# A change to a kernel

A Trainium2 kernel in Tile. Each change is traced through the code before it is run; then its result is given, and at the end why.

## The inputs

From the reference program:

~~~python
D_MODEL = 2048
BATCH = 1
SEQ = 256
DEPTH = 1
CHUNK = 64
Q_BLOCK = 128
ROPE_THETA = 10000.0
NORM_EPS = 1e-6
N_HEADS = 16
N_KV_HEADS = 4
HEAD_DIM = 128
ATTN_WIDTH = N_HEADS * HEAD_DIM
KV_WIDTH = N_KV_HEADS * HEAD_DIM
TOPK_MAX = 256
N_IDX_HEADS = 16
IDX_DIM = 64
SSM_EXPAND = 2
SSM_WIDTH = SSM_EXPAND * D_MODEL
SSM_HEAD_DIM = 64
SSM_HEADS = SSM_WIDTH // SSM_HEAD_DIM
SSM_GROUPS = 8
SSM_STATE = 128
CONV_WIDTH = 4
CONV_CH = SSM_WIDTH + 2 * SSM_GROUPS * SSM_STATE
D_FF = -(-8 * D_MODEL // (3 * 256)) * 256
IN_SIZES = (ATTN_WIDTH, KV_WIDTH, KV_WIDTH, N_IDX_HEADS * IDX_DIM, IDX_DIM, N_IDX_HEADS, SSM_WIDTH, CONV_CH, SSM_HEADS)
IN_COLS = sum(IN_SIZES)
kernel_name = 'hybrid_dsa_ssd_block'
_drawn_inputs = setup_inputs
def setup_inputs(seed: int = 0) -> dict:
    key = jax.random.key(seed)
    ks = jax.random.split(key, 20)
    f32 = jnp.float32
    L = DEPTH
    def nrm(k, shape, fan_in):
        return jax.random.normal(k, shape, f32) * (fan_in ** -0.5)
    def gain(k, shape):
        return 1.0 + 0.02 * jax.random.normal(k, shape, f32)
    dt0 = jnp.exp(jax.random.uniform(ks[8], (L, SSM_HEADS), f32, minval=math.log(1e-3), maxval=math.log(1e-1)))
    return {
        'x': jax.random.normal(ks[0], (BATCH, SEQ, D_MODEL), f32),
        'w_in': nrm(ks[1], (L, D_MODEL, IN_COLS), D_MODEL),
        'w_gate': nrm(ks[2], (L, D_MODEL, 2 * D_MODEL), D_MODEL),
        'w_attn_branch': nrm(ks[3], (L, ATTN_WIDTH, D_MODEL), ATTN_WIDTH),
        'w_ssm_branch': nrm(ks[4], (L, SSM_WIDTH, D_MODEL), SSM_WIDTH),
        'w_out': nrm(ks[5], (L, D_MODEL, D_MODEL), D_MODEL),
        'conv_w': nrm(ks[6], (L, CONV_WIDTH, CONV_CH), CONV_WIDTH),
        'conv_b': 0.02 * jax.random.normal(ks[7], (L, CONV_CH), f32),
        'dt_bias': dt0 + jnp.log(-jnp.expm1(-dt0)),
        'a_log': jnp.log(jax.random.uniform(ks[9], (L, SSM_HEADS), f32, minval=1.0, maxval=16.0)),
        'd_skip': 1.0 + 0.1 * jax.random.normal(ks[10], (L, SSM_HEADS), f32),
        'g_ssm_norm': gain(ks[11], (L, SSM_WIDTH)),
        'g_mix': gain(ks[12], (L, D_MODEL)),
        'g_ffn': gain(ks[13], (L, D_MODEL)),
        'w_ffn_in': nrm(ks[14], (L, D_MODEL, 2 * D_FF), D_MODEL),
        'w_ffn_out': nrm(ks[15], (L, D_FF, D_MODEL), D_FF),
        'g_final': gain(ks[16], (D_MODEL,)),
    }
def setup_inputs(seed=0):
    import zlib
    import numpy as np
    out = dict(_drawn_inputs(seed))
    spreads = {}
    factors = {'conv_b': 3.793, 'g_ssm_norm': 5.338, 'g_ffn': 4.174, 'g_final': 2.904}
    for name, (base, spread) in spreads.items():
        noise = np.random.default_rng([zlib.crc32(name.encode()), seed]).standard_normal(out[name].shape)
        drawn = base * np.exp(spread * noise) if base else spread * noise
        out[name] = __import__('jax').numpy.asarray(drawn.astype(out[name].dtype))
    for name, factor in factors.items():
        out[name] = (out[name] * factor).astype(out[name].dtype)
    return out
~~~

## The kernel

This version passes the check below. Parts that the changes do not touch are left out, as marked.

~~~python
import math
from contextlib import ExitStack, nullcontext
import concourse.bass as bass
import concourse.tile as tile
from concourse import mybir
from concourse._compat import with_exitstack
F32 = mybir.dt.float32
F32R = mybir.dt.float32r
AF = mybir.ActivationFunctionType
ALU = mybir.AluOpType
AX = mybir.AxisListType
P = 128
S = 256
T = S // P
D = 2048
KT = D // P
HD = 128
NH = 16
NKV = 4
NIDX = 16
IDX = 64
TOPK = 64
W_SSM = 4096
GROUPS = 8
SH = 64
HPG = SH // GROUPS
DFF = 5632
NPAIR = DFF // 512
EPS = 1e-6
NEG_VIS = -3.0e38
NEG_SEL = -3.4028e38
NEG_BIAS = -1.0e30
PAIR_GROUPS = ((0, 4, (1, 1, 1, 0)), (4, 8, (1, 1, 1, 0)), (8, 11, None))
QUADS = (1, 1, 1, 0)
MIXES = (
    ((0, 0, 0, 0), ()),
    ((1, 1, 0, 0), ((2, 0), (2, 1), (0, 0), (1, 0), (0, 1), (1, 1), (3, 0), (3, 1))),
    ((1, 1, 1, 0), ((3, 0), (3, 1), (0, 0), (1, 0), (2, 0), (0, 1), (1, 1), (2, 1))),
    ((1, 1, 1, 0), ((3, 0), (3, 1), (0, 1), (0, 0), (1, 0), (2, 0), (1, 1), (2, 1))),
)
START = 4
THREE = (10,)
FOUR = (16,)
NHL = 5
AHEAD = 60
PLAIN = 2
def mix_of(block):
    return MIXES[0 if block < PLAIN else 2 if block in THREE else 3 if block in FOUR else 1]
BANK, FREES, LATER = range(3)
C_GM = 0
C_CW = 16
C_CB = 208
C_GF = 256
C_GS = 272
C_DS = 304
C_N = 336
K_ID = 0
K_TRI = 128
K_T = 256
K_CA = 256
K_SA = 384
K_CI = 512
K_SI = 576
K_V0 = 640
K_V1 = 768
K_N = 1024
@with_exitstack
def hybrid_block(ctx, tc, xt, x, consts, cols, heads, gfin, w_a, w_i, w_m, w_g, w_ab, w_sb, w_o, w_f1, w_f2, out):
    nc = tc.nc
    cp = ctx.enter_context(tc.tile_pool(name="cp", bufs=1))
    wraw = ctx.enter_context(tc.tile_pool(name="wraw", bufs=3))
    whi = ctx.enter_context(tc.tile_pool(name="whi", bufs=NHL))
    wlo = ctx.enter_context(tc.tile_pool(name="wlo", bufs=NHL))
    big = ctx.enter_context(tc.tile_pool(name="big", bufs=11))
    mid = ctx.enter_context(tc.tile_pool(name="mid", bufs=8))
    ev = ctx.enter_context(tc.tile_pool(name="ev", bufs=4))
    sm = ctx.enter_context(tc.tile_pool(name="sm", bufs=2))
    smx_ctx = ctx.enter_context(ExitStack())
    smx = smx_ctx.enter_context(tc.tile_pool(name="smx", bufs=2))
    dp = ctx.enter_context(tc.tile_pool(name="dp", bufs=1, space=bass.MemoryType.DRAM))
    uop = smx_ctx.enter_context(tc.tile_pool(name="uop", bufs=1))
    pctx = ctx.enter_context(ExitStack())
    mm = pctx.enter_context(tc.tile_pool(name="mm", bufs=4, space=bass.MemoryType.PSUM))
    trp = pctx.enter_context(tc.tile_pool(name="trp", bufs=4, space=bass.MemoryType.PSUM))
    uid = [0]
    def nm(s):
        uid[0] += 1
        return f"{s}_{uid[0]}"
    def big_t(shape, dt=F32, name="b"):
        return big.tile(shape, dt, tag="s8", name=nm(name))
    def mid_t(shape, dt=F32, name="m"):
        return mid.tile(shape, dt, tag="s4", name=nm(name))
    def ev_t(shape, name):
        return ev.tile(shape, F32, tag="ev", name=nm(name))
    def tr_t(shape, name="tr"):
        return trp.tile(shape, F32, tag="tr", name=nm(name))
    def sd_t(shape, name="sd"):
        return trp.tile(shape, F32, tag="tr", name=nm(name))
    PRE = 3000
    hi_ops = []
    xt_sb = [big_t([P, 8, S], name="xt") for _ in range(2)]
    def load_xt(k0, k1):
        i = k0 // 8
        nc.sync.dma_start(xt_sb[i][:, k0 % 8 : k0 % 8 + k1 - k0, :], xt[:, k0:k1, :])
    kc = cp.tile([P, K_T], F32, name="kc")
    tabs = mid_t([P, K_N - K_T], name="tabs")
    colp = cp.tile([P, C_N], F32, name="colp")
    headp = cp.tile([SH, 2], F32, name="headp")
    ident = kc[:, K_ID : K_ID + P]
    tri = kc[:, K_TRI : K_TRI + P]
    neg_half = cp.tile([P, T], F32, name="neg_half")
    nc.gpsimd.memset(neg_half, -0.5)
    nc.scalar.activation(cp.tile([P, T], F32, name="early"), neg_half, AF.Copy)
    def ccol(base, i):
        return colp[:, base + i : base + i + 1]
    def rstd_of(ssq, n, name, eng=nc.gpsimd):
        w = ssq.shape[1]
        v = sm.tile([P, w], F32, tag="rv", name=nm("rv"))
        eng.tensor_scalar(v, ssq, 1.0 / n, EPS, ALU.mult, ALU.add)
        r = sm.tile([P, w], F32, tag=name, name=nm(name))
        nc.gpsimd.tensor_tensor(r, v, neg_half[:, :w], ALU.pow)
        q = sm.tile([P, w], F32, tag="rq", name=nm("rq"))
# ... lines 123 to 131 left out
    def hl_tiles():
        return whi.tile([P, 1024], F32R, tag="hi", name=nm("hi")), wlo.tile([P, 1024], F32R, tag="lo", name=nm("lo"))
    def gemm(w, first, N, nk, lhs, before=None, late=0):
        ps = [mm.tile([P, 512], F32, tag="mm", name=nm("mm")) if before is None else tr_t([P, 512], "mm") for _ in range(T)]
        held = []
        def one(t, kt, rh, rl):
            lh, ll = lhs(kt, t)
            o = ps[t][:, :N]
            nc.tensor.matmul(o, lh, rh, start=(kt == 0), stop=False)
            nc.tensor.matmul(o, lh, rl, start=False, stop=False)
            nc.tensor.matmul(o, ll, rh, start=False, stop=(kt == nk - 1))
        kt = 0
        for c in range(nk // 4):
            if before is not None:
                before(c)
            with tc.high_priority(PRE):
                raw = wraw.tile([P, 4, 512], F32, tag="raw", name=nm("raw"))
                rawf = raw.rearrange("p k n -> p (k n)")
                if before is None or c > 0:
                    nc.sync.dma_start(rawf[:, : 4 * N], w[first + c])
                else:
                    for q in range(2):
                        first_load = nc.sync.dma_start(rawf[:, q * N : (q + 1) * N], w[first][:, q * N : (q + 1) * N])
            if before is not None and c == 0:
                with tc.issue_after(first_load.ins):
                    before(0, 1)
                    with tc.high_priority(PRE):
                        nc.sync.dma_start(rawf[:, 2 * N : 4 * N], w[first][:, 2 * N : 4 * N])
            for h in range(2):
                src = rawf[:, 2 * h * N : 2 * (h + 1) * N]
                with tc.high_priority(PRE):
                    if nk - late <= kt < nk - 8:
                        hi, lo = mid_t([P, 1024], F32R, name="hi"), mid_t([P, 1024], F32R, name="lo")
                    else:
                        hi, lo = hl_tiles()
                    step = N if before is not None and kt == 0 else 2 * N
                    for q in range(0, 2 * N, step):
                        o = slice(q, q + step)
                        hi_ops.append(nc.scalar.activation(hi[:, o], src[:, o], AF.Copy))
                        nc.vector.tensor_tensor(lo[:, o], src[:, o], hi[:, o].bitcast(F32), ALU.subtract)
                for k in range(2):
                    rh = hi[:, k * N : (k + 1) * N]
                    rl = lo[:, k * N : (k + 1) * N]
                    for t in range(T):
                        if t > 0 and kt >= nk - late:
                            held.append((t, kt, rh, rl))
                        else:
                            one(t, kt, rh, rl)
                    kt += 1
        for a in held:
            one(*a)
        return ps
    def split(dst_hi, dst_lo, src, g=None):
        if g is None:
            nc.scalar.activation(dst_hi, src, AF.Copy)
            nc.vector.tensor_tensor(dst_lo, src, dst_hi.bitcast(F32), ALU.subtract)
        else:
            nc.scalar.activation(dst_hi, src, AF.Copy, scale=g)
            nc.vector.scalar_tensor_tensor(dst_lo, src, g, dst_hi.bitcast(F32), ALU.mult, ALU.subtract)
    def trans_split(src, dst_hi, dst_lo, gbase=None):
        for h in range(2):
            tp = tr_t([P, 2, S])
            for c in range(2):
                for t in range(T):
                    o = (2 * h + c) * P
                    nc.tensor.transpose(tp[:, c, t * P : (t + 1) * P], src(t, o), ident)
            if gbase is None:
                split(dst_hi[:, 2 * h : 2 * h + 2, :], dst_lo[:, 2 * h : 2 * h + 2, :], tp)
            else:
                for c in range(2):
                    k = 2 * h + c
                    split(dst_hi[:, k, :], dst_lo[:, k, :], tp[:, c, :], colp[:, gbase + k : gbase + k + 1])
    ua = [big_t([P, 2, 8, P], F32R, name="ua") for _ in range(4)]
    def xt_of(k):
        return xt_sb[k // 8][:, k % 8, :]
# ... lines 207 to 219 left out
    def lhs_u(k, t):
        q, j = divmod(k, 4)
        return ua[q][:, 0, 2 * j + t, :], ua[q][:, 1, 2 * j + t, :]
    def lhs_of(hi, lo):
        def f(k, t):
            i, j = divmod(k, 8)
            return hi[i][:, j, t * P : (t + 1) * P], lo[i][:, j, t * P : (t + 1) * P]
        return f
    def lhs_quads(tiles):
        def f(k, t):
            a = tiles[k // 4]
            return a[:, 0, k % 4, t * P : (t + 1) * P], a[:, 1, k % 4, t * P : (t + 1) * P]
        return f
    wzf = smx.tile([P, 512], F32, tag="rtmp", name="wz")[:, :256]
# ... lines 234 to 244 left out
    onec = cp.tile([P, 1], F32, name="onec")
    nc.gpsimd.memset(onec, 1.0)
    rstd = cp.tile([P, T], F32, name="rstd")
    def rs(t):
        return rstd[:, t : t + 1]
    rope = smx.tile([P, 384], F32, tag="rope", bufs=1, name="rope")
    def rope_apply(dst, src, t, nh, half):
# ... lines 252 to 254 left out
        tmp = smx.tile([P, 512], F32, tag="rtmp", name=nm("rtmp"))
# ... lines 256 to 265 left out
        nc.vector.tensor_tensor(tv[:, :, 1, :], sv[:, :, 0, :], sb_, ALU.mult)
        nc.vector.tensor_tensor(dv[:, :, 0, :], dv[:, :, 0, :], tv[:, :, 0, :], ALU.subtract)
        nc.vector.tensor_tensor(dv[:, :, 1, :], dv[:, :, 1, :], tv[:, :, 1, :], ALU.add)
    widx = smx.tile([P, T, NIDX], F32, tag="widx", bufs=1, name="widx")
    dcols = cp.tile([P, 4, SH], F32, name="dcols")
    acum_d = dp.tile([SH, 384], F32, name="acum_d")
    kbd_h = mid_t([P, 2, S], F32R, name="kbdh")
    kbd_l = mid_t([P, 2, S], F32R, name="kbdl")
    isc = [cp.tile([P, P * (t + 1)], F32, name=f"isc{t}") for t in range(T)]
    inits = [tabs[:, K_V0 - K_T : K_V0 - K_T + P], tabs[:, K_V1 - K_T : K_V1 - K_T + S]]
    seen = [False] * T
    def operand_sums(f):
        sub = lambda o, a, b: nc.vector.tensor_tensor(o, a, b, ALU.subtract)
        nc.vector.tensor_tensor(f[:, 4, :], f[:, 1, :], f[:, 3, :], ALU.add)
        sub(f[:, 5, :], f[:, 4, :], f[:, 0, :])
        sub(f[:, 6, :], f[:, 2, :], f[:, 5, :])
        sub(f[:, 7, :], f[:, 0, :], f[:, 1, :])
    us = uop.tile([P, 2, 2, 3, P], F32R, name="us")
    us = [us[:, 0], us[:, 1]]
    uf = []
    for q in range(2):
        f = big_t([P, 8, P], name="uf")
        uf.append(f)
        for k in range(2):
            o = f[:, 2 * k : 2 * k + 2, :].rearrange("p t n -> p (t n)")
            nc.scalar.activation(o, xt_of(4 * q + k), AF.Copy, scale=ccol(C_GM, 4 * q + k))
        operand_sums(f)
        split(us[q][:, 0], us[q][:, 1], f[:, 4:7, :])
    manual = ctx.enter_context(ExitStack())
    manual.enter_context(tc.manual_schedule(engines={mybir.EngineType.PE, mybir.EngineType.Activation}))
    clock, events, count = [0], [], [0]
    sevens, closing = [False], [False]
    def plan_step(job, n):
        n, kind = n if isinstance(n, tuple) else (n, BANK)
        count[0] += 1
        events.append((clock[0] + n, count[0], kind, job))
    def advance(job):
        try:
            plan_step(job, next(job["steps"]))
        except StopIteration:
            job["done"] = True
    def job_of(steps):
        job = {"steps": steps, "done": False}
        advance(job)
        return job
    def finish(job, till=lambda: False):
        while not job["done"] and not till():
            events[:] = [e for e in events if e[3] is not job]
            advance(job)
    def tick(n):
        clock[0] += n
        flush()
        pump()
        fired = False
        for e in sorted(events, key=lambda e: e[:2]):
            if e[0] > clock[0] or e not in events or e[2] != FREES and sevens[0] or e[2] == BANK and (fired or closing[0]):
                continue
            events.remove(e)
            fired = fired or e[2] == BANK
            advance(e[3])
    chunks = []
    def mixed_chunks(w, first, N, mix):
        return [(w, first + 2 * q + part, N, bool(mix[0][q] and part == 0)) for q, part in mix[1]]
    for i in range(2 + GROUPS + 1 + NKV):
        chunks += [(w_m, 8 * i + c, 512, False) for c in range(8)] if i < PLAIN else mixed_chunks(w_m, 8 * i, 512, mix_of(i))
        if i == 2:
            chunks += mixed_chunks(w_i, 0, 384, MIXES[1])
        if 3 <= i <= 2 + GROUPS:
            chunks += [(w_sb, 4 * (i - 3) + c, 512, False) for c in range(4)]
    for i in range(2):
        chunks += mixed_chunks(w_g, 8 * i, 512, mix_of(15 + i))
    ready = {}
    room = [NHL]
    lows = []
    newest = [None]
    def flush():
        for f in lows:
            f()
        lows.clear()
    def feed():
        raws = []
        def load(n):
            w, i, N, _ = chunks[n]
            raw = wraw.tile([P, 4, 512], F32, tag="raw", name=nm("raw")).rearrange("p k n -> p (k n)")
            with tc.high_priority(PRE):
                nc.sync.dma_start(raw[:, : 4 * N], w[i])
            raws.append(raw)
        load(0)
        load(1)
        for n, (w, i, N, seven) in enumerate(chunks):
            raw = raws.pop(0)
            b = ready[n] = {}
            def part(src, *keys):
                w = src.shape[1]
                hi, lo = (v[:, :w] for v in hl_tiles())
                nc.scalar.activation(hi, src, AF.Copy)
                flush()
                def low():
                    newest[0] = nc.vector.tensor_tensor(lo, src, hi.bitcast(F32), ALU.subtract).ins
                lows.append(low)
                u = w // len(keys)
                for j, k in enumerate(keys):
                    b[k] = hi[:, j * u : (j + 1) * u], lo[:, j * u : (j + 1) * u]
            def ask():
                while room[0] == 0:
                    yield
                room[0] -= 1
            tile_of = lambda j, m=1: raw[:, j * N : (j + m) * N]
            if seven:
                yield from ask()
                flush()
                ta, tb = (mid_t([P, 1024], name="ts")[:, : 2 * N] for _ in range(2))
                nc.vector.tensor_tensor(ta, tile_of(2, 2), tile_of(1, 2), ALU.subtract)
                part(tile_of(0, 2), 0, 1)
                if n + 2 < len(chunks):
                    load(n + 2)
                yield from ask()
                part(ta, 4, 5)
                nc.vector.tensor_tensor(tb[:, :N], tile_of(3), ta[:, :N], ALU.subtract)
                nc.vector.tensor_tensor(tb[:, N:], tile_of(0), tb[:, :N], ALU.subtract)
                yield from ask()
                part(tb, 6, 7)
                yield from ask()
                part(tile_of(3), 3)
            else:
                for k in range(2):
                    yield from ask()
                    part(tile_of(2 * k, 2), k)
                    if k == 0 and n + 2 < len(chunks):
                        load(n + 2)
    feeder = feed()
    def pump():
        next(feeder, None)
    at = [0]
    def operand(n, key):
        if key not in ready.get(n, ()):
            pump()
        flush()
        return ready[n][key]
    def give():
        room[0] += 1
        pump()
    def products(ps, left, alloc, a, uses):
        begun = set()
        for c, b in uses:
            if c not in ps:
                ps[c] = alloc(c)
                begun.add(c)
        for x, part in ((a[0], 0), (a[0], 1), (a[1], 0)):
            for c, b in uses:
                left[c] -= 1
                nc.tensor.matmul(ps[c], x, b[part], start=c in begun, stop=left[c] == 0)
                begun.discard(c)
    def plain_chunk(ps, left, alloc, a_of, n, cuts, edge, done=None, close=False):
        steps = [(k, t) for k in range(2) for t in range(T)]
        if edge:
            steps.sort(key=lambda u: u[1])
        for k, t in steps:
            hi, lo = operand(n, k)
            products(ps, left, alloc, a_of(k, t), [((t, i), (hi[:, o : o + m], lo[:, o : o + m])) for i, (o, m) in enumerate(cuts)])
            if t == T - 1:
                give()
            if done is not None and k == 1:
                done(t)
            closing[0] = close and (k, t) >= (0, 1)
            tick(6)
        closing[0] = False
    def bank(n):
        return lambda c: mm.tile([P, 512], F32, tag="mm", name=nm("mm"))[:, :n]
    def plain(nk, N, lhs, done):
        ps = {}
        left = {(t, i): 3 * nk for t in range(T) for i in range(2)}
        for c in range(nk // 2):
            n = at[0]
            at[0] += 1
            first, last = c == 0, c == nk // 2 - 1
            plain_chunk(ps, left, bank(N), lambda k, t: lhs(2 * c + k, t), n, ((0, N), (N, N)), first or last,
                        (lambda t: done(t, ps[t, 0], ps[t, 1])) if last else None)
    last_add = [None]
    third = None
    def mixed(block=None, alloc=ev_t, N=512, scaled=False):
        mix, order = MIXES[1] if block is None else mix_of(block)
        n7 = sum(mix)
        left = {1: 3 * n7, 5: 3 * n7, 6: 3 * n7, 7: 3 * n7, (1, 1): 3 * (KT - 2 * n7)}
        left.update({c: 3 * (KT - n7) for c in ((0, 0), (0, 1), (1, 0))})
        ps, x = {}, {}
        get = lambda c: tr_t([P, 512], f"p{c}")[:, :N] if isinstance(c, int) else bank(N)(c)
        def add(o, i, v):
            last_add[0] = nc.vector.tensor_tensor(x[o], ps[i], x[v], ALU.add).ins
        def done(t):
            for i, o in enumerate(((1, 2), (3, 4))[t]):
                if i == 0 and scaled:
                    last_add[0] = nc.vector.scalar_tensor_tensor(x[o], ps[t, i], rs(t), x[o], ALU.mult, ALU.add).ins
                else:
                    add(o, (t, i), o)
        made = 0
        for j, (q, part) in enumerate(order):
            n = at[0]
            at[0] += 1
            if not (mix[q] and part == 0):
                k0 = 0 if not mix[q] and part == 0 else 4
                last = j == len(order) - 1
                if last and scaled:
                    for t in range(T):
                        nc.scalar.activation(x[2 * t + 1], x[2 * t + 1], AF.Copy, scale=rs(t))
                plain_chunk(ps, left, get, lambda k, t: op_u(q, k0 + 2 * k + t), n, ((0, N), (N, N)), j == 0 or last, done if last else None, j + 1 < len(order) and mix[order[j + 1][0]] and order[j + 1][1] == 0)
                continue
            finish(third if mix[2] else operands)
            sevens[0] = True
            made += 1
            for m, (c, l, r) in enumerate(((1, 0, 1), ((0, 0), 2, 0), (7, 1, 5), (5, 8, 4), (6, 9, 6), ((1, 0), 3, 7), ((0, 1), 12, 3))):
                products(ps, left, get, op_u(q, 13 if l == 1 and q == 2 else l), [(c, operand(n, r))])
                if m % 2 or m == 6:
                    give()
                if made == n7:
                    if c == 1:
                        xa, xb = alloc([P, T, 512], name="xa"), alloc([P, T, 512], name="xb")
                        x.update({1: xa[:, 0, :N], 3: xa[:, 1, :N], 2: xb[:, 0, :N], 4: xb[:, 1, :N]})
                        nc.scalar.activation(x[1], ps[1], AF.Copy)
                    elif c == 6:
                        add(2, 6, 1)
                        add(3, 7, 2)
                        add(4, 5, 3)
                        add(2, 5, 2)
                tick(3)
            sevens[0] = made < n7
        return (x[1], x[3]), (x[2], x[4])
    def index_pairs(tok, npair, h0):
        for pr in range(npair):
            tq = tr_t([P, S])
            for t in range(T):
                nc.tensor.transpose(tq[:, t * P : (t + 1) * P], tok[:, t, pr * P : (pr + 1) * P], ident)
            tmp = mid_t([P, 2, S], F32R, name="qtmp")
            qh, ql = tmp[:, 0, :], tmp[:, 1, :]
            nc.scalar.activation(qh, tq, AF.Copy)
            yield (3, FREES)
            nc.vector.tensor_tensor(ql, tq, qh.bitcast(F32), ALU.subtract)
            yield 15
            for t in range(T):
                n = P * (t + 1)
                dots = sd_t([P, 2, S])
                tt = slice(t * P, (t + 1) * P)
                nc.tensor.matmul(dots[:, :, :n], qh[:, tt], kbd_h[:, :, :n], start=True, stop=False)
                nc.tensor.matmul(dots[:, :, :n], qh[:, tt], kbd_l[:, :, :n], start=False, stop=False)
                nc.tensor.matmul(dots[:, :, :n], ql[:, tt], kbd_h[:, :, :n], start=False, stop=True)
                rl = smx.tile([P, 2, S], F32, tag="rtmp", name=nm("relu"))
                nc.scalar.activation(rl[:, :, :n], dots[:, :, :n], AF.Relu)
# ... lines 513 to 519 left out
    def head_steps():
        raw = big_t([P, T, 400], name="rawa")
        for t in range(T):
            nc.scalar.activation(raw[:, t, :], ps_a[t][:, :400], AF.Copy)
        yield (6, FREES)
        sq2 = sm.tile([P, T, 2], F32, tag="sq2", bufs=1, name="sq2")
        xin = [big_t([P, D], name="xin") for _ in range(T)]
        for t in range(T):
            nc.scalar.dma_start(xin[t], x[t * P : (t + 1) * P, :])
# ... lines 529 to 534 left out
        ssq = sm.tile([P, T], F32, tag="ssq", name="ssq_x")
# ... lines 536 to 542 left out
        yield (3, FREES)
        wk0 = mid_t([P, 1024], name="wk0")
        wk1 = mid_t([P, 1024], name="wk1")
        kdup = wk0[:, 0:256].rearrange("p (t n) -> p t n", t=T)
        dtok = wk0[:, 256:384].rearrange("p (t n) -> p t n", t=T)
# ... lines 548 to 559 left out
        tp = tr_t([P, S])
# ... lines 561 to 593 left out
        tp = tr_t([P, S])
# ... lines 595 to 604 left out
        tp = tr_t([P, 4, SH])
# ... lines 606 to 608 left out
    def operand_steps():
        for q, f in enumerate(uf):
            nc.scalar.activation(ua[q][:, 0, 1, :], f[:, 7, :], AF.Copy)
        yield (6, FREES)
        for q, f in enumerate(uf):
            nc.vector.tensor_tensor(ua[q][:, 1, 1, :], f[:, 7, :], ua[q][:, 0, 1, :].bitcast(F32), ALU.subtract)
    def third_steps():
# ... lines 616 to 629 left out
        yield (6, LATER)
    def op_u(q, i):
        if i < 8:
            return ua[q][:, 0, i, :], ua[q][:, 1, i, :]
        j = {8: 0, 9: 1, 12: 2, 13: 3}[i]
        return us[q][:, 0, j, :], us[q][:, 1, j, :]
    def index_steps(v):
# ... lines 637 to 646 left out
        for t in range(T):
            for r in range(TOPK // 8):
                m8 = sm.tile([P, 8], F32, tag="m8", name=nm("m8"))
# ... lines 650 to 654 left out
    for _ in range(3):
# ... lines 656 to 679 left out
    def convs(v, cb, dst):
        for n in range(2):
            yield 6
            yield from conv_steps(v[n], cb + n, dst[:, 4 * n : 4 * n + 4, :])
    bT = big_t([P, 8, S], name="bT")
    cT = big_t([P, 8, S], name="cT")
    def plain_u():
        xa, xb = ev_t([P, T, 512], name="xa"), ev_t([P, T, 512], name="xb")
        def done(t, *banks):
            for v, p in zip((xa, xb), banks):
                nc.scalar.activation(v[:, t, :], p, AF.Copy, scale=rs(t))
        plain(KT, 512, lhs_u, done)
        return (xa[:, 0, :], xa[:, 1, :]), (xb[:, 0, :], xb[:, 1, :])
    conv_b = job_of(convs(plain_u(), 8, bT))
    v = plain_u()
    operands = job_of(operand_steps())
    finish(conv_b)
    conv_c = job_of(convs(v, 10, cT))
    def paced(v):
        return nc.gpsimd.tensor_copy(sm.tile([P, 1], F32, tag="pace", bufs=1, name=nm("pace")), v[:, 0:1]).ins
    first_e = paced(v[0][0])
    first_x = []
    acc_d = dp.tile([S, D], F32, name="acc_d")
    def decay_steps(g, Es):
        for q in range(2):
            E = big_t([P, 4, 384], name="E")
# ... lines 706 to 715 left out
        cbm = smx.tile([P, 384], F32, tag="cbm", bufs=1, name=nm("cbm"))
# ... lines 717 to 732 left out
    def decay(g):
        Es = []
        decays[g] = Es, job_of(decay_steps(g, Es))
    def ssm_steps(g, xk, z, res):
# ... lines 737 to 778 left out
        yh = mid_t([P, 4, S], F32R, name="yh")
        yl = mid_t([P, 4, S], F32R, name="yl")
# ... lines 781 to 801 left out
        part = smx.tile([P, 512], F32, tag="rtmp", name=nm("ysq"))[:, :S]
# ... lines 803 to 807 left out
        sq = sm.tile([P, T], F32, tag="ssq", name=nm("ssq"))
        nc.vector.tensor_copy(sq, sqp)
        res.append(rstd_of(sq, 512, "rsg"))
    def ssm_out(g, job, res):
        finish(job, lambda: res)
        yh, yl = res[:2]
        for nb in range(0, 4, 2):
            part = big_t([P, T, 1024], name="sums")
            def done(t, *banks):
                finish(job)
                for n, p in enumerate(banks):
                    nc.scalar.activation(part[:, t, n * 512 : (n + 1) * 512], p, AF.Copy, scale=res[2][:, t : t + 1])
                d = acc_d[t * P : (t + 1) * P, nb * 512 : (nb + 2) * 512]
                if g == 0:
                    nc.gpsimd.dma_start(d, part[:, t, :])
                else:
                    nc.gpsimd.dma_start(d, part[:, t, :], accum_op=ALU.add)
# ... lines 825 to 844 left out
    def heads_T(tok, dst):
        for h in range(2):
            tp = tr_t([P, 2, S])
            for c in range(2):
                for t in range(T):
                    o = (2 * h + c) * P
                    nc.tensor.transpose(tp[:, c, t * P : (t + 1) * P], tok[:, t, o : o + P], ident)
            nc.scalar.activation(dst[:, 2 * h : 2 * h + 2, :], tp, AF.Copy)
            yield 6
    vh = big_t([P, 2, T, 512], F32R, name="vh")
    kTt = mid_t([P, 4, S], name="kT")
    def key_steps(k, v):
        kt_ = mid_t([P, T, 512], name="ktok")
        for t in range(T):
            rope_apply(kt_[:, t, :], k[t], t, 4, 64)
            yield (6, FREES)
            nc.scalar.activation(vh[:, 0, t, :], v[t], AF.Copy, scale=rs(t))
            yield (3, FREES)
            nc.vector.scalar_tensor_tensor(vh[:, 1, t, :], v[t], rs(t), vh[:, 0, t, :].bitcast(F32), ALU.mult, ALU.subtract)
            yield (3, FREES)
        yield 6
        yield from heads_T(kt_, kTt)
# ... lines 867 to 871 left out
    acc = [big_t([P, D], name="acc") for _ in range(T)]
    ya_hi = [big_t([P, 8, S], F32R, name="yah") for _ in range(2)]
    ya_lo = [big_t([P, 8, S], F32R, name="yal") for _ in range(2)]
    def attn_steps(j, q, sg):
# ... lines 876 to 884 left out
        for t in range(T):
# ... lines 886 to 898 left out
            mx = sm.tile([P, 4], F32, tag="mx", name=nm("mx"))
            top = nc.vector.tensor_reduce(mx, sc, AX.X, ALU.max, negate=True)
            den = sm.tile([P, 4], F32, tag="den", name=nm("den"))
# ... lines 902 to 914 left out
        def spread(t, s):
            tp = tr_t([P, 512])
            for h in range(4):
                nc.tensor.transpose(tp[:, h * P : (h + 1) * P], scs[t][0][:, h, s * P : (s + 1) * P], ident)
            pT = pTs[t, s] = mid_t([P, 2, 512], F32R, name="pT")
            nc.scalar.activation(pT[:, 0, :], tp, AF.Copy)
            yield (6, FREES)
            nc.vector.tensor_tensor(pT[:, 1, :], tp, pT[:, 0, :].bitcast(F32), ALU.subtract)
        def values(t):
            av = sd_t([P, 4, P], name="av")
            avf = av.rearrange("p h q -> p (h q)")
            jd = slice(j * HD, (j + 1) * HD)
            for s in range(t + 1):
                pT = pTs[t, s]
                nc.tensor.matmul(avf, vh[:, 0, s, jd], pT[:, 0, :], start=(s == 0), stop=False)
                nc.tensor.matmul(avf, vh[:, 0, s, jd], pT[:, 1, :], start=False, stop=False)
                nc.tensor.matmul(avf, vh[:, 1, s, jd], pT[:, 0, :], start=False, stop=(s == t))
            i, o = divmod(4 * j, 8)
            yh, yl = (v[i][:, o : o + 4, t * P : (t + 1) * P] for v in (ya_hi, ya_lo))
            nc.scalar.activation(yh, av, AF.Copy)
            yield (6, FREES)
            nc.vector.tensor_tensor(yl, av, yh.bitcast(F32), ALU.subtract)
        yield from spread(0, 0)
        yield 6
        yield from spread(1, 0)
        yield 6
        yield from spread(1, 1)
        yield 6
        yield from values(0)
        yield 6
        yield from values(1)
        yield (48, LATER)
        for t in range(T):
            a = acc[t][:, j * 512 : (j + 1) * 512]
            with tc.issue_after(top.ins):
                nc.vector.tensor_tensor(a, a, sg[t], ALU.mult)
    def load_acc(j):
        c = slice(j * 512, (j + 1) * 512)
        for t in range(T):
            nc.gpsimd.dma_start(acc[t][:, c], acc_d[t * P : (t + 1) * P, c])
    load_acc(0)
    for j in range(NKV):
        v = mixed(3 + GROUPS + j)
        if j + 1 < NKV:
            with tc.issue_after(paced(v[0][0])):
                load_acc(j + 1)
        attn = job_of(attn_steps(j, *v))
    sga = []
    for nb in range(0, 4, 2):
        gate = mixed(3 + GROUPS + NKV + nb // 2, ev_t if nb == 0 else mid_t)
        if nb == 2:
            finish(attn)
        for v in gate:
            for t in range(T):
                nc.scalar.activation(v[t], v[t], AF.Sigmoid, scale=rs(t))
            sga.append(v)
    manual.close()
    smx_ctx.close()
    xtra = [ctx.enter_context(tc.tile_pool(name="xtra", bufs=1, reuse_waits="tile"))]
    lhs_ya = lhs_of(ya_hi, ya_lo)
    mT = []
    for nb in range(4):
        ps = gemm(w_ab, 4 * nb, 512, KT, lhs_ya)
        sg = sga[nb]
        for t in range(T):
            a = acc[t][:, nb * 512 : (nb + 1) * 512]
            nc.vector.tensor_tensor(sg[t], ps[t], sg[t], ALU.mult)
            nc.vector.tensor_tensor(a, a, sg[t], ALU.add)
        m = big_t([P, 2, 4, S], F32R, name="mT")
        trans_split(lambda t, c: acc[t][:, nb * 512 + c : nb * 512 + c + P], m[:, 0], m[:, 1])
        mT.append(m)
    shifted = [None]
    def quad_steps(q):
        f = big_t([P, 16, P], name="opf")
        for h in range(2):
            tp = tr_t([P, 2, S])
            for c in range(2):
                for t in range(T):
                    o = (4 * q + 2 * h + c) * P
                    nc.tensor.transpose(tp[:, c, t * P : (t + 1) * P], h_sb[t][:, o : o + P], ident)
            for c in range(2):
                k = 2 * h + c
                shifted[0] = nc.scalar.activation(
                    f[:, 2 * k : 2 * k + 2, :], tp[:, c, :].rearrange("p (t n) -> p t n", t=T), AF.Copy, scale=ccol(C_GF, 4 * q + k)
                ).ins
        yield None
        sub = lambda o, a, b: nc.vector.tensor_tensor(o, a, b, ALU.subtract)
        pairs = f[:, 0:8, :].rearrange("p (k t) n -> p k t n", t=T)
        if QUADS[q]:
            nc.vector.tensor_tensor(f[:, 8, :], f[:, 1, :], f[:, 3, :], ALU.add)
            sub(f[:, 9, :], f[:, 8, :], f[:, 0, :])
            sub(f[:, 1, :], f[:, 0, :], f[:, 1, :])
            sub(f[:, 12, :], f[:, 2, :], f[:, 9, :])
            sub(f[:, 10:12, :], pairs[:, 2:4, 0, :], pairs[:, 2:4, 1, :])
        else:
            sub(f[:, 8:12, :], pairs[:, :, 0, :], pairs[:, :, 1, :])
        a = big_t([P, 2, 8, P], F32R, name="opa")
        b = mid_t([P, 2, 4, P], F32R, name="opb")
        split(a[:, 0], a[:, 1], f[:, 0:8, :])
        split(b[:, 0], b[:, 1], f[:, 8:12, :])
        if QUADS[q]:
            split(ext[:, q, 0, :], ext[:, q, 1, :], f[:, 12, :])
        def get(i):
            if i < 8:
                return a[:, 0, i, :], a[:, 1, i, :]
            if i < 12:
                return b[:, 0, i - 8, :], b[:, 1, i - 8, :]
            return ext[:, q, 0, :], ext[:, q, 1, :]
        yield get
    def halves(raw, cuts):
        out = {}
        for i, n in cuts:
            hi, lo = (v[:, : n * 512] for v in hl_tiles())
            src = raw[:, i : i + n, :].rearrange("p k n -> p (k n)")
            nc.scalar.activation(hi, src, AF.Copy)
            low = nc.vector.tensor_tensor(lo, src, hi.bitcast(F32), ALU.subtract)
            out["low"] = low.ins
            for j in range(n):
                out[i + j] = hi[:, j * 512 : (j + 1) * 512], lo[:, j * 512 : (j + 1) * 512]
        return out
    nts = [0]
    def fetch(w, i, seven):
        with tc.high_priority(PRE):
            raw = wraw.tile([P, 4, 512], F32, tag="raw", name=nm("raw"))
            nc.sync.dma_start(raw.rearrange("p k n -> p (k n)"), w[i])
            if not seven:
                return halves(raw, ((0, 2), (2, 2)))
            b = halves(raw, ((0, 2),))
            nts[0] += 1
            ta = mid_t([P, 2, 512], name="ta")
            tb = mid_t([P, 2, 512], name="tb") if nts[0] % 2 else xtra[0].tile([P, 2, 512], F32, tag="tb", name=nm("tb"))
            nc.vector.tensor_tensor(ta, raw[:, 2:4, :], raw[:, 1:3, :], ALU.subtract)
            nc.vector.tensor_tensor(tb[:, 0, :], raw[:, 3, :], ta[:, 0, :], ALU.subtract)
            b["last"] = nc.vector.tensor_tensor(tb[:, 1, :], raw[:, 0, :], tb[:, 0, :], ALU.subtract)
            for base, t in ((6, tb), (4, ta)):
                for j, v in halves(t, ((0, 2),)).items():
# ... lines 1051 to 1053 left out
            return b
    lhs_m = lhs_quads(mT)
    h_sb = [big_t([P, D], name="h") for _ in range(T)]
    ops = []
    ext = mid_t([P, 4, 2, P], F32R, name="opx")
    sq4 = sm.tile([P, T, 4], F32, tag="sq4", name="sq4_h")
    for nb in range(4):
        xr = ev_t([P, T, 512], "xr")
        for t in range(T):
            nc.gpsimd.dma_start(xr[:, t, :], x[t * P : (t + 1) * P, nb * 512 : (nb + 1) * 512])
        ps = gemm(w_o, 4 * nb, 512, KT, lhs_m)
# ... lines 1065 to 1079 left out
    ssq2 = sm.tile([P, T], F32, tag="ssq", name="ssq_h")
    nc.vector.tensor_reduce(ssq2, sq4, AX.X, ALU.add)
    rstd2 = cp.tile([P, T], F32, name="rstd2")
    nc.vector.tensor_copy(rstd2, rstd_of(ssq2, D, "rs0"))
    pctx.close()
    mm = ctx.enter_context(tc.tile_pool(name="mmf", bufs=7, space=bass.MemoryType.PSUM, reuse_waits="tile"))
    trp = ctx.enter_context(tc.tile_pool(name="trf", bufs=1, space=bass.MemoryType.PSUM, reuse_waits="tile"))
    sq5 = sm.tile([P, T, 5], F32, tag="sq5", bufs=1, name="sq5")
    def block7(w, first, quads, get, ahead=None, after=None):
        n7 = sum(quads)
        n1 = 4 * len(quads) - 2 * n7
        left = {i: 3 * n7 for i in (1, 6, 7)}
# ... lines 1092 to 1094 left out
        ps = {}
        def prod(i, a, b):
            start = i not in ps
            if start:
                ps[i] = tr_t([P, 512], "p8") if i == 8 else mm.tile([P, 512], F32, tag="mm", name=nm(f"p{i}"))
            with tc.issue_after(after) if i == 8 and start else nullcontext():
                for j, (x, y) in enumerate(((a[0], b[0]), (a[0], b[1]), (a[1], b[0]))):
                    left[i] -= 1
                    nc.tensor.matmul(ps[i], x, y, start=start and j == 0, stop=left[i] == 0)
        order = [(q, part) for q in range(len(quads)) for part in range(2)]
# ... lines 1105 to 1132 left out
    def act_ops(src, seven, ext):
        a = big_t([P, 2, 8, P], F32R, name="act")
        f = xtra[0].tile([P, 7, P], F32, tag="f", name=nm("actf")) if seven else None
        for h in range(2):
# ... lines 1137 to 1152 left out
            else:
                split(a[:, 0, 4 * h : 4 * h + 4, :], a[:, 1, 4 * h : 4 * h + 4, :], tv)
        def get(i):
            if i < 8:
                return a[:, 0, i, :], a[:, 1, i, :]
            j = {8: 0, 9: 1, 12: 2}[i]
            for (eh, el), o, n in ext:
                if o <= j < o + n:
                    return eh[:, j - o, :], el[:, j - o, :]
        return get, a, ins.ins
    def pair(p, seven, ext):
        ps = block7(w_f1, 8 * p, QUADS, lambda q, i: ops[q](i), ahead if p == 0 else None)
# ... lines 1165 to 1167 left out
        add = lambda o, i, b: nc.vector.tensor_tensor(o, ps[i], b, ALU.add)
# ... lines 1169 to 1181 left out
        return act_ops(lambda t, o: (x2, x3)[t][:, o : o + P], seven, ext)
    def down7(first, quads, gets, after):
        for b in range(2):
            ps = block7(w_f2, first + 2 * len(quads) * b, quads, lambda q, i: gets[q](i), None, after)
# ... lines 1186 to 1188 left out
            def to_h(t, n, v):
                hv = h_sb[t][:, (2 * b + n) * 512 : (2 * b + n + 1) * 512]
                nc.vector.tensor_tensor(hv, hv, v, ALU.add)
# ... lines 1192 to 1206 left out
    for p0, p1, quads in PAIR_GROUPS:
        end = p1 == NPAIR
        acts = []
        if quads is not None:
            exb = big_t([P, 2, 8, P], F32R, name="actx")
            exs = xtra[0].tile([P, 2, 1, P], F32R, tag="ax", name=nm("actx"))
# ... lines 1213 to 1229 left out
        def lhs_a(k, t):
            return acts[k // 4][0](2 * (k % 4) + t)
        for nb in range(4):
# ... lines 1233 to 1244 left out
    for t in range(T):
        ssq3 = sm.tile([P, 1], F32, tag="ssq3", name=nm("ssq3"))
        nc.vector.tensor_reduce(ssq3, sq5[:, t, :], AX.X, ALU.add)
        r3 = rstd_of(ssq3, D, "rs3", nc.vector)
        for nb in range(4):
            a = hg[t][:, nb * 512 : (nb + 1) * 512]
            if t == 0 or nb == 1:
                nc.scalar.activation(a, a, AF.Copy, scale=r3)
            else:
                nc.vector.tensor_scalar_mul(a, a, r3)
            (nc.sync, nc.scalar)[nb % 2].dma_start(out[t * P : (t + 1) * P, nb * 512 : (nb + 1) * 512], a)
def _layout(inp):
    import numpy as np
    def f(name):
        return np.asarray(inp[name])
    def pack(w, cols, k0=0, k1=None):
        b = w[k0:k1, cols[0] : cols[1]]
        n = cols[1] - cols[0]
        c = b.shape[0] // 512
        return b.reshape(c, 4, 128, n).transpose(0, 2, 1, 3).reshape(c, 128, 4 * n)
    x = f("x")[0]
    w_in = f("w_in")[0]
    wg, wab, wsb, wo = f("w_gate")[0], f("w_attn_branch")[0], f("w_ssm_branch")[0], f("w_out")[0]
    wf1, wf2 = f("w_ffn_in")[0], f("w_ffn_out")[0]
    a = {}
    a["xt"] = np.ascontiguousarray(x.reshape(S, KT, P).transpose(2, 1, 0))
    a["x"] = np.ascontiguousarray(x)
    tok = np.arange(S, dtype=np.float32)
# ... lines 1273 to 1285 left out
    a["consts"] = cst
    a["cols"] = np.ascontiguousarray(np.concatenate([
        f("g_mix")[0].reshape(KT, P).T, f("conv_w")[0].reshape(4 * 48, P).T, f("conv_b")[0].reshape(48, P).T,
        f("g_ffn")[0].reshape(KT, P).T, f("g_ssm_norm")[0].reshape(32, P).T,
        np.repeat(f("d_skip")[0], 64).reshape(32, P).T], axis=1))
    a["heads"] = np.ascontiguousarray(np.stack([f("dt_bias")[0], f("a_log")[0]], axis=1))
    a["gfin"] = np.ascontiguousarray(f("g_final"))
    def pack2(n0, n1):
        b = np.concatenate([n0, n1], axis=1)
        n = b.shape[1]
        return b.reshape(-1, 2, 128, n).transpose(0, 2, 1, 3).reshape(-1, 128, 2 * n)
    def blocks(w, k0=0, k1=None):
        return np.concatenate([pack2(w[k0:k1, s : s + 512], w[k0:k1, s + 512 : s + 1024]) for s in range(0, D, 1024)])
    def pack7(n0, n1, quads):
        t = []
        for q, seven in enumerate(quads):
            r = [(n0[k * 128 : (k + 1) * 128], n1[k * 128 : (k + 1) * 128]) for k in range(4 * q, 4 * q + 4)]
            t.append(np.concatenate([r[1][0], r[0][0], r[0][1], r[1][1]] if seven else [*r[0], *r[1]], axis=1))
            t.append(np.concatenate([*r[2], *r[3]], axis=1))
        return np.stack(t)
    wa = np.concatenate([w_in[:, 3840:4176], w_in[:, 14416:14480]], axis=1)
    a["w_a"] = np.ascontiguousarray(pack(wa, (0, 400)))
    a["w_i"] = pack7(w_in[:, 3072:3456], w_in[:, 3456:3840], MIXES[1][0])
    u_cols = lambda s: w_in[:, s : s + 512]
    pairs = [(u_cols(12368), u_cols(12880)), (u_cols(13392), u_cols(13904))]
    pairs += [(u_cols(8272 + 512 * g), u_cols(4176 + 512 * g)) for g in range(GROUPS)]
    pairs += [(u_cols(2048), u_cols(2560))]
    pairs += [(u_cols(512 * j), wg[:, 2048 + 512 * j : 2560 + 512 * j]) for j in range(NKV)]
    a["w_m"] = np.concatenate([pack7(*p, mix_of(i)[0]) for i, p in enumerate(pairs)])
    a["w_g"] = np.concatenate([pack7(wg[:, b : b + 512], wg[:, b + 512 : b + 1024], mix_of(15 + i)[0]) for i, b in enumerate(range(0, D, 1024))])
    a["w_ab"] = np.concatenate([pack(wab, (s, s + 512)) for s in range(0, D, 512)])
    a["w_sb"] = np.concatenate([blocks(wsb, 512 * g, 512 * (g + 1)) for g in range(GROUPS)])
    a["w_o"] = np.concatenate([pack(wo, (s, s + 512)) for s in range(0, D, 512)])
    a["w_f1"] = np.concatenate([
        pack7(wf1[:, 512 * p : 512 * (p + 1)], wf1[:, DFF + 512 * p : DFF + 512 * (p + 1)], QUADS) for p in range(NPAIR)])
    a["w_f2"] = np.concatenate([
        pack7(wf2[512 * p0 : 512 * p1, b : b + 512], wf2[512 * p0 : 512 * p1, b + 512 : b + 1024], quads)
        for p0, p1, quads in PAIR_GROUPS if quads is not None for b in range(0, D, 1024)
    ] + [pack(wf2, (s, s + 512), 512 * PAIR_GROUPS[-1][0], DFF) for s in range(0, D, 512)])
    return a
def kernel(**inputs):
    import numpy as _np
    import concourse.bacc as _bacc
    import concourse.tile as _tile
    from concourse import mybir as _mybir
    from concourse.bass_utils import run_bass_kernel_spmd as _run
    nc = _bacc.Bacc("TRN2", target_bir_lowering=False, num_devices=1, dynamic_dma_scratch_size=4096)
    arrays, args = {}, []
    for name, a in _layout(inputs).items():
        arrays[f"in_{name}_dram"] = a
        args.append(nc.dram_tensor(f"in_{name}_dram", a.shape, _mybir.dt.from_np(a.dtype), kind="ExternalInput").ap())
    args.append(nc.dram_tensor("out_0_dram", (S, D), _mybir.dt.float32, kind="ExternalOutput").ap())
    with _tile.TileContext(nc, schedule_with_timeline_sim=True) as tc:
        hybrid_block(tc, *args)
    r = _run(nc, [arrays], core_ids=[0])
    return _np.asarray(r.results[0]["out_0_dram"]).reshape(1, S, D)
~~~

## The check

Each version is built for the chip and then run in the instruction-level simulator with its race detector on. The run must end, and the outputs must be finite and agree with the reference within bounds. A version can fail by a data race, a semaphore race, a deadlock, NaN or inf, wrong values, a read of memory that it has not written, or a refusal by the build. The simulator fills memory that was never written with NaN and refuses most reads of bytes that still belong to an earlier tile. Tile gives a tile its slot at its first write; tiles of one tag take their slots in the order in which the code first writes them, while other ready work may be reordered; a deadlock over slots is found when the kernel is built. The race detector takes semaphore waits and drains, with what follows from them, as order. Queue order serves between TensorE's matmuls and transposes, except in the row-tile case below; on another engine it does not order a compute instruction's write after an earlier compute instruction's read, whatever the distance. It also counts as data races, when nothing orders them, two engines on one PSUM bank and 32-partition quadrant, reads included; two matmuls from different row tiles of one tiling mode into one bank and quadrant; and two Pool instructions in which different Q7 cores both read or both write the same 16 partitions, the cores being counted from each operand's start partition. A wait on an engine's compute instruction covers its earlier compute instructions. Most reads of SBUF or PSUM bytes last written under another tensor's name are refused, padding included.

## Change 1, to the kernel above

~~~diff
--- before.py
+++ after.py
@@ -38,6 +38,11 @@
     ((1, 1, 1, 0), ((3, 0), (3, 1), (0, 0), (1, 0), (2, 0), (0, 1), (1, 1), (2, 1))),
     ((1, 1, 1, 0), ((3, 0), (3, 1), (0, 1), (0, 0), (1, 0), (2, 0), (1, 1), (2, 1))),
 )
+BRANCH = (
+    ((1,1,0,0), ((2, 0), (2, 1), (0, 0), (1, 0), (0, 1), (1, 1), (3, 0), (3, 1))),
+    ((1,1,1,1), ((0, 1), (0, 0), (1, 0), (2, 0), (3, 0), (1, 1), (2, 1), (3, 1))),
+)
+PACE = (12, 6, 12, 6)
 START = 4
 THREE = (10,)
 FOUR = (16,)
@@ -334,6 +339,8 @@
             chunks += [(w_sb, 4 * (i - 3) + c, 512, False) for c in range(4)]
     for i in range(2):
         chunks += mixed_chunks(w_g, 8 * i, 512, mix_of(15 + i))
+    for i in range(2):
+        chunks += mixed_chunks(w_ab, 8 * i, 512, BRANCH[i])
     ready = {}
     room = [NHL]
     lows = []
@@ -443,8 +450,9 @@
                         (lambda t: done(t, ps[t, 0], ps[t, 1])) if last else None)
     last_add = [None]
     third = None
-    def mixed(block=None, alloc=ev_t, N=512, scaled=False):
-        mix, order = MIXES[1] if block is None else mix_of(block)
+    def mixed(block=None, alloc=ev_t, N=512, scaled=False, plan=None, op=None, sums=None):
+        mix, order = plan or (MIXES[1] if block is None else mix_of(block))
+        op = op or op_u
         n7 = sum(mix)
         left = {1: 3 * n7, 5: 3 * n7, 6: 3 * n7, 7: 3 * n7, (1, 1): 3 * (KT - 2 * n7)}
         left.update({c: 3 * (KT - n7) for c in ((0, 0), (0, 1), (1, 0))})
@@ -468,13 +476,13 @@
                 if last and scaled:
                     for t in range(T):
                         nc.scalar.activation(x[2 * t + 1], x[2 * t + 1], AF.Copy, scale=rs(t))
-                plain_chunk(ps, left, get, lambda k, t: op_u(q, k0 + 2 * k + t), n, ((0, N), (N, N)), j == 0 or last, done if last else None, j + 1 < len(order) and mix[order[j + 1][0]] and order[j + 1][1] == 0)
+                plain_chunk(ps, left, get, lambda k, t: op(q, k0 + 2 * k + t), n, ((0, N), (N, N)), j == 0 or last, done if last else None, j + 1 < len(order) and mix[order[j + 1][0]] and order[j + 1][1] == 0)
                 continue
-            finish(third if mix[2] else operands)
+            finish(sums or (third if mix[2] else operands))
             sevens[0] = True
             made += 1
             for m, (c, l, r) in enumerate(((1, 0, 1), ((0, 0), 2, 0), (7, 1, 5), (5, 8, 4), (6, 9, 6), ((1, 0), 3, 7), ((0, 1), 12, 3))):
-                products(ps, left, get, op_u(q, 13 if l == 1 and q == 2 else l), [(c, operand(n, r))])
+                products(ps, left, get, op(q, 13 if op is op_u and l == 1 and q == 2 else l), [(c, operand(n, r))])
                 if m % 2 or m == 6:
                     give()
                 if made == n7:
@@ -968,26 +976,83 @@
             for t in range(T):
                 nc.scalar.activation(v[t], v[t], AF.Sigmoid, scale=rs(t))
             sga.append(v)
+    uy = {}
+    def branch_sums(quads):
+        for q in quads:
+            f = mid_t([P, 8, P], name="yf")
+            i, o = divmod(4 * q, 8)
+            yh, yl = (v[i][:, o : o + 2, :].rearrange("p k n -> p (k n)") for v in (ya_hi, ya_lo))
+            nc.vector.tensor_tensor(f[:, 0:4, :].rearrange("p k n -> p (k n)"), yh.bitcast(F32), yl.bitcast(F32), ALU.add)
+            operand_sums(f)
+            u = mid_t([P, 2, 4, P], F32R, name="uy")
+            uy[q] = u
+            yield (3, FREES)
+            nc.scalar.activation(u[:, 0], f[:, 4:8, :], AF.Copy)
+            yield (3, FREES)
+            nc.vector.tensor_tensor(u[:, 1], f[:, 4:8, :], u[:, 0].bitcast(F32), ALU.subtract)
+            yield (3, FREES)
+    def branch_op(plan):
+        def op(q, i):
+            j = {8: 0, 9: 1, 12: 2, 1: 3}.get(i)
+            if plan[0][q] and j is not None:
+                return uy[q][:, 0, j, :], uy[q][:, 1, j, :]
+            k, t = divmod(i, T)
+            k += 4 * q
+            v = (x[k // 8][:, k % 8, t * P : (t + 1) * P] for x in (ya_hi, ya_lo))
+            return tuple(v)
+        return op
+    mT = []
+    def gated(nb, v, t):
+        sg = sga[nb]
+        a = acc[t][:, nb * 512 : (nb + 1) * 512]
+        nc.vector.tensor_tensor(sg[t], v[t], sg[t], ALU.mult)
+        nc.vector.tensor_tensor(a, a, sg[t], ALU.add)
+    def branch_out():
+        m = big_t([P, 2, 4, S], F32R, name="mT")
+        mT.append(m)
+        return m
+    def turned(nb, m, h):
+        tp = tr_t([P, 2, S])
+        for c in range(2):
+            for t in range(T):
+                o = nb * 512 + (2 * h + c) * P
+                nc.tensor.transpose(tp[:, c, t * P : (t + 1) * P], acc[t][:, o : o + P], ident)
+        nc.scalar.activation(m[:, 0, 2 * h : 2 * h + 2, :], tp, AF.Copy)
+        yield (3, FREES)
+        nc.vector.tensor_tensor(m[:, 1, 2 * h : 2 * h + 2, :], tp, m[:, 0, 2 * h : 2 * h + 2, :].bitcast(F32), ALU.subtract)
+    def branch_steps(nb, v):
+        yield PACE[2]
+        for i in range(2):
+            for t in range(T):
+                with tc.issue_after(newest[0]):
+                    gated(nb + i, v[i], t)
+                yield PACE[3]
+            m = branch_out()
+            yield PACE[0]
+            for h in range(2):
+                yield from turned(nb + i, m, h)
+                yield PACE[1]
+    for i, plan in enumerate(BRANCH):
+        sums = job_of(branch_sums([q for q in range(4) if plan[0][q] and q not in uy]))
+        v = mixed(plan=plan, op=branch_op(plan), sums=sums)
+        if i == 0:
+            turn = job_of(branch_steps(0, v))
+    finish(turn)
     manual.close()
     smx_ctx.close()
     xtra = [ctx.enter_context(tc.tile_pool(name="xtra", bufs=1, reuse_waits="tile"))]
-    lhs_ya = lhs_of(ya_hi, ya_lo)
-    mT = []
-    for nb in range(4):
-        ps = gemm(w_ab, 4 * nb, 512, KT, lhs_ya)
-        sg = sga[nb]
-        for t in range(T):
-            a = acc[t][:, nb * 512 : (nb + 1) * 512]
-            nc.vector.tensor_tensor(sg[t], ps[t], sg[t], ALU.mult)
-            nc.vector.tensor_tensor(a, a, sg[t], ALU.add)
-        m = big_t([P, 2, 4, S], F32R, name="mT")
-        trans_split(lambda t, c: acc[t][:, nb * 512 + c : nb * 512 + c + P], m[:, 0], m[:, 1])
-        mT.append(m)
+    for i in range(2):
+        for t in range(T):
+            gated(2 + i, v[i], t)
+        m = branch_out()
+        trans_split(lambda t, c: acc[t][:, (2 + i) * 512 + c : (2 + i) * 512 + c + P], m[:, 0], m[:, 1])
     shifted = [None]
     def quad_steps(q):
         f = big_t([P, 16, P], name="opf")
-        for h in range(2):
-            tp = tr_t([P, 2, S])
+        tps = [tr_t([P, 2, S]) for _ in range(2)]
+        if q == 3:
+            tps.reverse()
+        for h, tp in enumerate(tps):
             for c in range(2):
                 for t in range(T):
                     o = (4 * q + 2 * h + c) * P
@@ -1313,7 +1378,7 @@
     pairs += [(u_cols(512 * j), wg[:, 2048 + 512 * j : 2560 + 512 * j]) for j in range(NKV)]
     a["w_m"] = np.concatenate([pack7(*p, mix_of(i)[0]) for i, p in enumerate(pairs)])
     a["w_g"] = np.concatenate([pack7(wg[:, b : b + 512], wg[:, b + 512 : b + 1024], mix_of(15 + i)[0]) for i, b in enumerate(range(0, D, 1024))])
-    a["w_ab"] = np.concatenate([pack(wab, (s, s + 512)) for s in range(0, D, 512)])
+    a["w_ab"] = np.concatenate([pack7(wab[:, b : b + 512], wab[:, b + 512 : b + 1024], BRANCH[i][0]) for i, b in enumerate(range(0, D, 1024))])
     a["w_sb"] = np.concatenate([blocks(wsb, 512 * g, 512 * (g + 1)) for g in range(GROUPS)])
     a["w_o"] = np.concatenate([pack(wo, (s, s + 512)) for s in range(0, D, 512)])
     a["w_f1"] = np.concatenate([
~~~

### Trace

1. Hunks in order.
 - Constants: `BRANCH` holds two plans, `PACE = (12, 6, 12, 6)`.
 - `chunks` gains 16 `w_ab` entries.
 - `mixed` gains `plan`, `op`, `sums`; its job call becomes `finish(sums or ...)`, and `l == 1 and q == 2` is tied to `op_u`.
 - The `w_ab` gemm loop is replaced by `branch_sums` (mid tiles `yf`, `uy`), `branch_op`, `gated` (`sga`, `acc`), `turned` (tag "tr") and `branch_steps`. Two `mixed` calls use `ev_t` for their outputs, then `finish(turn)`. The last two output blocks come after `smx_ctx.close()`.
 - `quad_steps` makes both "tr" tiles first and swaps them for q = 3.
 - `_layout` packs `w_ab` with `pack7`.

2. Packing and chunk indices. `pack7` gives two parts per quad, so 8 chunks of [128, 2048] per block and 16 for `w_ab`. `mixed_chunks(w_ab, 8 * i, ...)` indexes 8i + 2q + part, 0 to 15. Block 0 has quads 0 and 1 as sevens in both `BRANCH[0]` and the layout, and block 1 all four. The raw is 4 tiles of 512 columns. Consistent.

3. Operand mapping. Question: does `branch_op` return what `op_u` returned? For a seven, `products` asks l = 0, 2, 1, 8, 9, 3, 12. `{8: 0, 9: 1, 12: 2, 1: 3}` selects from `u`, which is the split of `f[:, 4:8]`, so l = 1 is f7 = f0 − f1, as in `ua[q][:, 0, 1, :]`. l = 0, 2, 3 go to (k, t) = (0,0), (1,0), (1,1) of the quad. `yh[:, o : o + 2, :]` flattens to k0t0, k0t1, k1t0, k1t1, the f0 to f3 order. In a plain quad, i = 1 fails `plan[0][q]` and takes k0t1. `left` for n7 = 4: (1,1) has 3·(16−8) = 24, matching 8 k tiles; the others have 3·12. The sums hold.

4. New operands' legality. `f` is SBUF fp32, the adds are VectorE SBUF to SBUF, `u` is F32R of 2·4·128·4 = 4096 B, the size of an s4 slot. `turned` reads one PSUM tensor per VectorE instruction, within the Trainium skill's limit of one PSUM tensor input. Nothing here is illegal.

5. The "ev" slots. Pool `ev` has 4 buffers, all of tag "ev". The gate with nb = 0 takes `ev_t`: xa, xb, call them slots A and B, which become `sga[0]` and `sga[1]`. The gate with nb = 2 takes `mid_t`. Branch block 0 takes `ev_t` by default: the other two, C and D, free because `finish(attn)` has issued the last reads of attention's `sg`. Branch block 1 takes `ev_t` again and needs A and B. Their last readers are `gated(0, ...)` and `gated(1, ...)`, issued by `branch_steps(0, v)`. Question: are those written before block 1's first write, `nc.scalar.activation(x[1], ps[1], AF.Copy)`, which comes at m = 0 of the fourth seven (`made == n7`)?

6. Event clock, run by hand. Let the clock be C when block 0 returns. `turn = job_of(branch_steps(0, v))` runs to `yield PACE[2]`: an int 12, hence kind BANK, due at C+12. Then `sums` starts, with FREES steps only. Block 1's order is (0,1), (0,0), (1,0), (2,0), (3,0), (1,1), (2,1), (3,1).
 - Chunk (0,1) is j = 0, so `edge` is true and the steps sort by t: (0,0), (1,0), (0,1), (1,1). `close` is `mix[0]` with next part 0: true.
 - Step (0,0): `closing` is false, the tick reaches C+6. The event at C+12 is not due.
 - Step (1,0): (1,0) >= (0,1) is true, so `closing` is true; the tick reaches C+12. The event is due, but `e[2] == BANK and (fired or closing[0])` skips it.
 - Steps (0,1) and (1,1): closing again, skipped at C+18 and C+24.
 - Chunk (0,0): `finish(sums ...)` drains only `sums`; `sevens[0] = True` comes before the first `tick(3)`. Each tick skips BANK through `e[2] != FREES and sevens[0]`. `sevens[0] = made < n7` stays true after sevens 1, 2 and 3.
 - Seven 4, m = 0: the copy into block 1's `xa` is issued. No `gated` has been written yet.

7. Is that only lateness? VectorE is not among the engines of `manual_schedule` (PE and Activation), so later VectorE work could overtake and release A. `gated` for nb = 0 needs `v` of block 0, `sga[0]` and `acc`, all earlier. The closing question is its wrapper `with tc.issue_after(newest[0])`.
 - The first `gated` runs at the first tick of chunk (1,1), after seven 4. `newest[0]` is by then the latest low part flushed.
 - In seven 4, `give()` runs at m = 1, 3, 5, 6; each frees one room and pumps. With 5 rooms the feeder can hold at most the seven's own four parts and one of (1,1) at its start. The parts of (1,1), (2,1) and (3,1) number six, so the gives issue further parts after m = 0, each with `nc.scalar.activation(hi, src, AF.Copy)`.
 - `tick` calls `flush()` before the events, so `newest[0]` is the subtract of such a part, which reads its `hi`.

8. The cycle. ScalarE's written order is fixed: the `x[1]` copy, then those `hi` copies. The `x[1]` copy waits for slot A. A is released after `gated(0, ...)` for t = 0 and 1. That is queued behind `newest[0]`, which reads a `hi` that ScalarE issues only after the `x[1]` copy. Nothing in this ring can move, whatever priority the VectorE work has. C and D cannot stand in for A: `gated` reads block 0's `v` as well.

9. Remaining places. "tr" banks: block 1's sevens hold p1, p7, p5, p6, all four; `turned` cannot intrude because BANK is held. Mid: `sga` 2 and `uy` 4, with `yf` and `ta`/`tb` transient in 8 slots; tight, and the total with other mids cannot be formed from what is printed. `quad_steps` takes two "tr" tiles of four, and the q = 3 reversal changes which is first written, not contents. `u_chunk`, `act_ops` and others are partly left out and not needed here.

10. Weighing. Steps 2 to 4 find the arithmetic right. Step 8 gives a ring that does not depend on schedule choice: ScalarE copy, slot A, `gated`, `newest[0]`, a later ScalarE copy. The build, which finds slot deadlocks, should stop there before any simulation. The forecast is a deadlock over the "ev" slots.

Verdict before the run: it deadlocks (chance of passing: 5 in 100).

### Result

The version deadlocked.

~~~text
DeadlockException: Deadlock detected!
Tile xa_1899_9830 (needed by I-9832, InstActivation from kernel.py::492) is waiting for a slot of tag 'ev' of pool 'ev' (bufs=4); all of that tag's slots are held by xa_1659_8682, xa_1816_9447, xb_1660_8683, xb_1817_9448.
Tile raw_1929_10042 (needed by I-10043, InstDMACopy from kernel.py::156) is waiting for a slot of tag 'raw' of pool 'wraw' (bufs=3); all of that tag's slots are held by raw_1878_9739, raw_1889_9783, raw_1898_9824.
If the tiles on a line above must be live at the same time, raise bufs= for their tag or give some of them another tag.
  line 1403, in kernel: with _tile.TileContext(nc, schedule_with_timeline_sim=True) as tc:
~~~

## Trying a fix

Steps 5 to 8 found this ring. `xa_1899_9830` is branch block 1's `xa`, `I-9832` its `x[1]` copy; `xa_1659_8682` and `xb_1660_8683` are `sga[0]` and `sga[1]`, the 1816 and 1817 tiles block 0's outputs. The wait of `raw_1929_10042` likely follows from the stalled ScalarE queue.

~~~diff
--- before.py
+++ after.py
@@ -1035,5 +1035,5 @@
     for i, plan in enumerate(BRANCH):
         sums = job_of(branch_sums([q for q in range(4) if plan[0][q] and q not in uy]))
-        v = mixed(plan=plan, op=branch_op(plan), sums=sums)
+        v = mixed(alloc=ev_t if i == 0 else big_t, plan=plan, op=branch_op(plan), sums=sums)
         if i == 0:
             turn = job_of(branch_steps(0, v))
~~~

Block 1's outputs leave tag "ev", so `x[1]` no longer waits for `gated`. Among 11 "s8" slots, `acc` and `ya` hold 6; `ua` and `vh` have had their last reads written. Two outputs and two early `mT` make 10, a third `mT` 11; the fourth can follow the finished `ya` reads. Each 4096-byte output fits an 8192-byte slot. Mid stays as it was, with no mid wait in the message. Left-out holders or a second, hidden fault remain the risk. Chance of passing: 84 in 100.

The patched version passed the check.

The run confirms that moving block 1's outputs to tag "s8" opens the ring and that its 11 slots hold them; the patched version was not run on a chip. It cures the fault, adds no `issue_after` edge, and keeps `BRANCH`, `PACE` and the paced job whole. It gives up two big slots until the last `gated` calls. The swap for q = 3 passed with the rest and was not tested alone. No other printed place needs mending.

## Why change 1 failed

Rule: a slot's release must not depend on work that has to come after the slot's next writer, whether by an engine's fixed order, an issue edge or data. Here the code's fixed ScalarE order and the `issue_after` edge make that dependence. Before the change every `MIXES` order with a seven opened with at least two plain chunks, and `w_ab` went through `gemm`, whose outputs took no "ev" slot.

On a chip. The build stops while the instructions are being ordered, so no program exists and nothing reaches a chip.

The trace in hindsight. Step 8 decided it, on the clock of step 6 and the `newest[0]` edge of step 7.

In step 5, "needs A and B" is false. `gated(0, ...)` is the last reader of both the gate's `xa` and block 0's `xa`, so it alone would free two slots, A and C, enough for the new `xa` and `xb`. The ring stands without `gated(1, ...)`.

In step 3, "the others have 3·12" holds only for the keys (0,0), (0,1) and (1,0); the keys 1, 5, 6 and 7 have 3·4 = 12, one triple for each seven. The 24 for (1,1), the 4096 B operand and the six plain parts hold. Step 9 left the mid slots open; the patched version, which leaves that pool's use unchanged, builds and passes, so they suffice.

To carry over. When a change reorders chunks whose ticks drive paced jobs, replay the clock with its blocking flags and see whether the job freeing a slot is issued before that slot's next writer. If it is issued later, that alone is no deadlock: check that nothing the job waits for, its `issue_after` edges included, leads back to work that must follow that writer.
